# A change to a kernel

A Trainium2 kernel in raw Bass. Each change is traced through the code before it is run; then its result is given, and at the end why.

## The inputs

From the reference program:

~~~python
D_MODEL = 1024
BATCH = 1
SEQ = 512
DEPTH = 1
CHUNK = 64
Q_BLOCK = 128
SB_HEADS = 8
SB_HD = 64
SB_DIM = SB_HEADS * SB_HD
ML_HEADS = 4
ML_HD = 128
ML_DIM = ML_HEADS * ML_HD
CONV_W = 4
MEM_LEN = 256
MEM_HEADS = 4
MEM_HD = 128
MEM_DIM = MEM_HEADS * MEM_HD
N_BRANCH = 3
N_KEYS = 128
N_EXPERTS = N_KEYS * N_KEYS
PEER_HEADS = 8
PEER_QDIM = 256
PEER_HALF = PEER_QDIM // 2
PEER_TOPK = 16
PEER_BLOCK = 128
EPS = 1e-6
IN_COLS = 3 * SB_DIM + 3 * ML_DIM + 2 * ML_HEADS + ML_DIM + MEM_DIM + N_BRANCH * D_MODEL
kernel_name = "hybrid_stickbreak_mlstm_memxattn_peer"
_drawn_inputs = setup_inputs
def setup_inputs(seed: int = 0) -> dict:
    key = jax.random.key(seed)
    ks = jax.random.split(key, 26)
    def nrm(k, shape, scale):
        return jax.random.normal(k, shape, jnp.float32) * scale
    L = DEPTH
    return {
        "x": nrm(ks[0], (BATCH, SEQ, D_MODEL), 1.0),
        "mem": nrm(ks[1], (BATCH, MEM_LEN, D_MODEL), 1.0),
        "g_mix": 1.0 + nrm(ks[2], (L, D_MODEL), 0.1),
        "w_in": nrm(ks[3], (L, D_MODEL, IN_COLS), D_MODEL ** -0.5),
        "b_igate": nrm(ks[4], (L, ML_HEADS), 0.1),
        "b_fgate": 3.0 + nrm(ks[5], (L, ML_HEADS), 0.5),
        "conv_w": nrm(ks[6], (L, CONV_W, 2 * ML_DIM), 0.5),
        "conv_b": nrm(ks[7], (L, 2 * ML_DIM), 0.02),
        "ml_norm_g": 1.0 + nrm(ks[8], (L, ML_HD), 0.1),
        "mem_norm_g": 1.0 + nrm(ks[9], (L, D_MODEL), 0.1),
        "w_mem_kv": nrm(ks[10], (L, D_MODEL, 2 * MEM_DIM), D_MODEL ** -0.5),
        "q_norm_g": 1.0 + nrm(ks[11], (L, MEM_HD), 0.1),
        "k_norm_g": 1.0 + nrm(ks[12], (L, MEM_HD), 0.1),
        "w_sb_o": nrm(ks[13], (L, SB_DIM, D_MODEL), SB_DIM ** -0.5),
        "w_ml_o": nrm(ks[14], (L, ML_DIM, D_MODEL), ML_DIM ** -0.5),
        "w_mem_o": nrm(ks[15], (L, MEM_DIM, D_MODEL), MEM_DIM ** -0.5),
        "b_gate": nrm(ks[16], (L, N_BRANCH * D_MODEL), 0.1),
        "w_out": nrm(ks[17], (L, D_MODEL, D_MODEL), D_MODEL ** -0.5),
        "g_ffn": 1.0 + nrm(ks[18], (L, D_MODEL), 0.1),
        "w_peer_q": nrm(ks[19], (L, D_MODEL, PEER_HEADS * PEER_QDIM), D_MODEL ** -0.5),
        "peer_k1": nrm(ks[20], (L, PEER_HEADS, N_KEYS, PEER_HALF), PEER_HALF ** -0.5),
        "peer_k2": nrm(ks[21], (L, PEER_HEADS, N_KEYS, PEER_HALF), PEER_HALF ** -0.5),
        "peer_u": nrm(ks[22], (L, N_EXPERTS, D_MODEL), D_MODEL ** -0.5),
        "peer_v": nrm(ks[23], (L, N_EXPERTS, D_MODEL), 0.5),
    }
def setup_inputs(seed=0):
    import zlib
    import numpy as np
    out = dict(_drawn_inputs(seed))
    spreads = {}
    factors = {'b_igate': 64.0, 'conv_b': 3.348, 'q_norm_g': 3.16, 'k_norm_g': 3.259}
    for name, (base, spread) in spreads.items():
        noise = np.random.default_rng([zlib.crc32(name.encode()), seed]).standard_normal(out[name].shape)
        drawn = base * np.exp(spread * noise) if base else spread * noise
        out[name] = __import__('jax').numpy.asarray(drawn.astype(out[name].dtype))
    for name, factor in factors.items():
        out[name] = (out[name] * factor).astype(out[name].dtype)
    return out
~~~

## The kernel

This version passes the check below. Parts that the changes do not touch are left out, as marked.

~~~python
from contextlib import ExitStack
import concourse.bass as bass
import numpy as np
from concourse import mybir
F32 = mybir.dt.float32
F32R = mybir.dt.float32r
BF16 = mybir.dt.bfloat16
U32 = mybir.dt.uint32
ALU = mybir.AluOpType
ACT = mybir.ActivationFunctionType
AX = mybir.AxisListType
P = 128
T = 512
TT = T // P
D = 1024
KD = D // P
MEM = 256
MT = MEM // P
SBH, SBD = 8, 64
MLH = 4
NH = 4
HD = 128
BANK = 512
CAUSAL_AT = [0, 512, 1024, 896]
CAUSAL = 1280
EPS = 1e-6
HD_SCALE = HD ** -0.5
PH = 8
TOPK = 16
NKEYS = 128
NEG = -3.0e38
GT = 8
PAIR = 2
BLK = 32
NBLK = T // BLK
CH = 4
NCH = NKEYS // CH
# ... lines 38 to 43 stand in the diff
ITEMS = 102
PARTS = ((0, 0), (0, 1), (1, 0))
EXP_AFTER, TURN_AFTER = (10, 20, 30, 40), (20, 30, 40, 46)
C_MIX, C_MEM, C_FFN, C_BGATE, C_CONVW, C_CONVB, C_MLG, C_QG, C_KG, NCOLS = 0, 8, 16, 24, 48, 80, 88, 89, 90, 91
def at_least(eng, sem, value):
    if isinstance(value, int) and value <= 0:
        return
    eng.wait_ge(sem, value)
def build(nc, A, out, gates_dram, pre_dram, acts_dram):
    ctx = ExitStack()
    with ctx:
        def sb(name, cols, dt=F32, rows=P):
            return ctx.enter_context(nc.sbuf_tensor(name, [rows, cols], dt))
        def sem(name):
            return ctx.enter_context(nc.semaphore(name))
        ident = sb("ident", P)
        neg_tri = sb("neg_tri", P)
        neg_ones = sb("neg_ones", P)
        iota_top = sb("iota_top", TOPK)
        eps_col = sb("eps_col", 1)
        cols = sb("cols", NCOLS)
        qg_scaled = sb("qg_scaled", 1)
        bif = sb("bif", 2, rows=4)
        sums = sb("sums", 64)
        roots = sb("roots", 64)
        rstd = sb("rstd", 64)
        key_cols = sb("key_cols", 32)
        den = sb("den", 32)
        STORE = 52240
        place = {}
        def carve(name, at, size, dt=F32):
            assert at + size <= STORE, (name, at + size)
            with ExitStack() as held:
                if at:
                    held.enter_context(nc.sbuf_tensor("before_" + name, [P, at], F32))
                place[name] = held.enter_context(nc.sbuf_tensor(name, [P, size], dt))
            return place[name][:, :]
        def carve_r(name, at, size):
            return carve(name, at, size, F32R)
        xs = carve("xs", 0, 4096)
        mems = carve("mems", 4096, 2048)
        xT_r = carve_r("xT_r", 6144, 8192)
        w_raw = carve("w_raw", 14336, 4096)
        w_r = carve_r("w_r", 18432, 4096)
        projT = carve("projT", 22528, 8192)
        sb_v = carve("sb_v", 30720, 2048)
        ml_v = carve("ml_v", 32768, TT * MLH * (HD + 1))
        ml_o = carve("ml_o", 34832, 2048)
        mem_q = carve("mem_q", 36880, 2048)
        y_sbT = carve("y_sbT", 38928, 2048)
        y_mlT = carve("y_mlT", 40976, 2048)
        y_memT = carve("y_memT", 43024, 2048)
        rows = carve("rows", 40976, 4096)
        work = carve("work", 45072, 5120)
# ... lines 98 to 117 left out
        u_raw = [carve(f"uraw{s}", at, 1024) for s, at in enumerate((12288, 13312, 22528, 23552))]
        u_pairs = [carve_r(f"u_r{s}", at, 2048) for s, at in enumerate((24576, 10240, 18432, 20480))]
# ... lines 120 to 135 left out
        v_pairs = [carve_r(f"v_r{s}", at, 2048) for s, at in enumerate((28672, 30720, 32768, 24576))]
# ... lines 137 to 175 left out
        r_abs, r_f, r_lf, r_b, r_a, r_max, r_m, r_zero = (row(n) for n in range(8))
# ... lines 177 to 209 left out
        ps = ctx.enter_context(nc.psum_tensor("ps", [P, 8 * BANK], F32))
        def bank(b, n=1):
            return ps[:, b * BANK:(b + n) * BANK]
# ... lines 213 to 223 left out
        proj_out, n_out, pq_out, h_out = sem("proj_out"), sem("n_out"), sem("pq_out"), sem("h_out")
# ... lines 225 to 229 left out
        rows_made, thr_made, cols_turned, cols_out = sem("rows_made"), sem("thr_made"), sem("cols_turned"), sem("cols_out")
# ... lines 231 to 233 left out
        suffix_done, a_ready, a_masked, y_done, y_out = (
            sem("suffix_done"), sem("a_ready"), sem("a_masked"), sem("y_done"), sem("y_out"))
# ... lines 236 to 269 left out
        def _(pool):
# ... lines 271 to 310 left out
            low_ws(0, I_G + 2)
            mask_keep(0)
            low_ws(I_G + 2, 1)
            for h in range(SBH):
# ... lines 315 to 317 left out
                low_ws(I_G + 2 * h + 3, 2)
            for h in range(MLH):
                pool.wait_ge(w_ready, h + 1)
                keep_causal(lk[h % 2], False, w_masked)
                if h >= 1:
                    low_ws(I_G + 18 + h, 1)
            low_ws(I_G + 22, 4)
# ... lines 325 to 334 left out
        def _(sp):
# ... lines 336 to 345 left out
            with sp.Fori(1, (I_G + 2) // 4) as i:
                for s in range(4):
                    load_item(i * 4 + s, s)
            load_item(I_G + 2, 0)
            load_item(I_G + 3, 1)
            for m in range(24):
                load_item(I_G + m + 4, (I_G + m) % 4)
# ... lines 353 to 355 left out
            sp.wait_ge(my_done, NH)
# ... lines 357 to 448 left out
        def _(pe):
            def turn(dst, src, rows_=P):
                return pe.transpose(dst, src, ident[0:rows_, 0:rows_])
# ... lines 452 to 455 left out
                for k in range(KD):
                    if landed is not None:
                        pe.wait_ge(landed, k + 1)
                    for ww, wa in PARTS:
                        ins = pe.matmul(bank(b), wr4[:, s, ww, k * P:(k + 1) * P], act[:, wa, k, :],
                                        start=k == 0 and ww + wa == 0, stop=k == KD - 1 and ww == 1)
                ins.then_inc(item_done, 1)
            def n_item(n, s, j, b0, act, tiles, landed=None):
                take_item(n)
                for k in range(2):
                    if landed is not None:
                        pe.wait_ge(landed, (2 * j + k) // 2 + 1)
                    for t in range(tiles):
                        for ww, wa in PARTS:
                            ins = pe.matmul(bank(b0 + t), act[:, wa, 2 * j + k, t * P:(t + 1) * P],
                                            wr4[:, s, ww, k * BANK:(k + 1) * BANK],
                                            start=j == 0 and k == 0 and ww + wa == 0,
                                            stop=j == 3 and k == 1 and ww == 1, skip_group_check=True)
                ins.then_inc(item_done, 1)
            pe.wait_ge(const_set, CONSTS)
            pe.wait_ge(const_made, 3)
            pe.wait_ge(scaled, TT)
            for k in range(KD):
                for i in range(TT):
                    ins = turn(bank(k)[:, i * P:(i + 1) * P], xs3[:, i, k * P:(k + 1) * P])
                ins.then_inc(turned, 1)
            for n in range(4):
                t_item(n, n % 2, n, xr4, landed=xT_out if n == 0 else None)
            pe.wait_ge(scaled, TT + MT)
            for k in range(KD):
                for i in range(MT):
                    ins = turn(bank(4 + k // 2)[:, (k % 2 * MT + i) * P:(k % 2 * MT + i + 1) * P],
                               mems3[:, i, k * P:(k + 1) * P])
                ins.then_inc(turned, 1)
            with pe.Fori(1, I_IF // 4) as i:
                for s in range(4):
                    pe.wait_ge(proj_out, i * 4 + (s - 3))
                    t_item(i * 4 + s, s % 2, s, xr4)
            for g in range(2):
                pe.wait_ge(proj_out, I_IF - 3 + g)
                t_item(I_IF + g, g, g, xr4)
            for b in range(4):
                if b == 0:
                    pe.wait_ge(memT_out, KD)
                elif b == 1:
                    pe.wait_ge(proj_out, I_IF)
                    pe.wait_ge(rows_made, 1)
                elif b >= 2:
                    pe.wait_ge(n_out, (b - 1) * TT)
                for j in range(4):
                    n = I_N + 4 * b + j
                    n_item(n, n % 2, j, 4 * (1 - b % 2), xr4, TT)
            pe.wait_ge(n_out, 3 * TT)
            for b in range(2):
# ... lines 510 to 523 stand in the diff
                return ps[:, at:at + T - q0 * P]
            def part(buf, kt, q0=None, q1=TT):
                q0 = kt if q0 is None else q0
                return buf[:, CAUSAL_AT[kt] + (q0 - kt) * P:CAUSAL_AT[kt] + (q1 - kt) * P]
            def sb_scores(h):
                at_least(pe, a_ready, h - 1)
                r = slice(SBD * (h % 2), SBD * (h % 2) + SBD)
                for kt in range(TT):
                    ins = pe.matmul(causal(h % 2, kt), projT3[r, 4 + h // 2, kt * P:(kt + 1) * P],
                                    projT3[r, h // 2, kt * P:T], start=kt != 3, stop=False, skip_group_check=True)
                ins.then_inc(z_ready, 1)
            def sb_suffix(h):
                pe.wait_ge(keep_masked, h + 1)
                for kt in range(TT):
                    for k2 in range(kt, TT):
                        ins = pe.matmul(causal(h % 2, kt, k2), neg_tri[:, :] if k2 == kt else neg_ones[:, :],
                                        part(lk[h % 2], k2), start=False, stop=k2 == TT - 1, skip_group_check=True)
                ins.then_inc(suffix_done, 1)
            def sb_values(h):
                pe.wait_ge(a_masked, h + 1)
                at_least(pe, y_out, h - 1)
                r = slice(SBD * (h % 2), SBD * (h % 2) + SBD)
                for kt in range(TT):
                    ins = pe.matmul(bank(6)[r, kt * P:T], sb_v3[:, kt, h * SBD:(h + 1) * SBD],
                                    part(aw[h % 2], kt), start=kt == 0, stop=kt == TT - 1)
                ins.then_inc(y_done, 1)
            def gate_item(m):
                at_least(pe, pre_out, m)
                n = I_G + m
                t_item(n, n % 2, 7, xr4)
            sb_scores(0)
# ... lines 555 to 560 stand in the diff
                if h >= 1:
                    sb_values(h - 1)
                gate_item(2 * h + 2)
            sb_values(SBH - 1)
            pe.wait_ge(silu_done, 8)
            pe.wait_ge(sel_made, 2)
            pe.wait_ge(y_out, SBH)
            def ml_scores(h):
                at_least(pe, num_out, h - 1)
                at_least(pe, d_ready, h)
                pe.matmul(bank(6), sel3[:, h, :], r_max, start=True, stop=True)
                for kt in range(TT):
                    ins = pe.matmul(causal(h % 2, kt), projT3[:, 12 + h, kt * P:(kt + 1) * P],
                                    projT3[:, 8 + h, kt * P:T], start=kt != 3, stop=True, skip_group_check=True)
                ins.then_inc(s_ready, 1)
            def ml_values(h):
                pe.wait_ge(w_masked, h + 1)
                for t in range(TT):
                    at = (h % 2 * 3 + t // 2) * BANK + (t % 2) * (HD + 1)
                    for kt in range(t + 1):
                        ins = pe.matmul(ps[:, at:at + HD + 1], part(lk[h % 2], kt, t, t + 1), ml_v4[:, kt, h, :],
                                        start=kt == 0, stop=kt == t)
                ins.then_inc(num_done, 1)
            ml_scores(0)
            ml_scores(1)
            gate_item(17)
            for h in range(MLH):
                ml_values(h)
                if h + 2 < MLH:
                    ml_scores(h + 2)
                gate_item(18 + h)
            pe.wait_ge(qk_normed, 1)
            pe.wait_ge(num_out, MLH)
            for h in range(NH):
                for t in range(TT):
                    ins = turn(bank(h)[:, t * P:(t + 1) * P], mem_q3[:, t, h * HD:(h + 1) * HD])
                ins.then_inc(qkT_done, 1)
            for h in range(NH):
                for t in range(MT):
                    ins = turn(bank(4 + h // 2)[:, (h % 2 * MT + t) * P:(h % 2 * MT + t + 1) * P],
                               mem_k3[:, t, h * HD:(h + 1) * HD])
            ins.then_inc(qkT_done, 1)
            gate_item(22)
            pe.wait_ge(qkT_out, NH + 1)
            def mem_scores(h):
                at_least(pe, mexp_ready, h - 1)
                for t in range(TT):
                    at = (h % 2) * 2 * BANK + t * MEM
                    ins = pe.matmul(ps[:, at:at + MEM], mem_qT3[:, h, t * P:(t + 1) * P], mem_kT3[:, h, :],
# ... lines 610 to 620 stand in the diff
                    for t in range(TT):
# ... lines 622 to 627 stand in the diff
                    ins = pe.matmul(bank(6), mem_v3[:, m, h * HD:(h + 1) * HD], probsT[:, h % 2, m, :],
                                    start=m == 0, stop=m == MT - 1)
                ins.then_inc(my_done, 1)
            pe.wait_ge(ml_normed, 1)
            pe.wait_ge(mexp_ready, NH)
            for h in range(MLH):
                for t in range(TT):
                    ins = turn(bank(h)[:, t * P:(t + 1) * P], y_ml4[:, t, h, :])
                ins.then_inc(mlT_done, 1)
            def branch(b):
                pe.wait_ge(y_lo, b + 1)
                for i in range(4):
                    n, b0 = I_BR + i, (4 + 2 * i) % 8
                    take_item(b * 4 + n)
                    if isinstance(b, int) and b == 0:
                        pe.wait_ge(*((mpT_out, NH), (my_out, NH), (mlT_out, 2), (mlT_out, MLH))[i])
                    else:
                        pe.wait_ge(br_used, b * 8 + (2 * i - 6))
                    for e in range(2):
                        for k in range(4):
                            for ww, wa in PARTS:
                                at = (wa * 4 + k) * T
                                act = y_r[:, at:at + T] if isinstance(b, int) else y_r[:, bass.ds(b * 8 * T + at, T)]
                                ins = pe.matmul(bank(b0 + e), wr4[:, n % 2, ww, (e * 4 + k) * P:(e * 4 + k + 1) * P],
                                                act, start=k == 0 and ww + wa == 0, stop=k == 3 and ww == 1)
                    ins.then_inc(item_done, 1)
            branch(0)
            with pe.Fori(1, 3) as b:
                branch(b)
            pe.wait_ge(gated, 24)
            for b in range(2):
                for j in range(4):
                    n = I_OUT + 4 * b + j
                    n_item(n, n % 2, j, 4 * b, gr4, TT, landed=m_lo if b == 0 else None)
            pe.wait_ge(h_normed, 1)
            for k in range(KD):
                for i in range(TT):
                    ins = turn(bank(k)[:, i * P:(i + 1) * P], hs3[:, i, k * P:(k + 1) * P])
                ins.then_inc(hT_done, 1)
            def key_scores(g, s):
                pe.wait_ge(pq_out, g + 1)
                at_least(pe, score_out, g - 1)
                for t in range(TT):
                    ins = pe.matmul(bank(4 + s % 2)[:, t * P:(t + 1) * P], qryT3[:, s, t * P:(t + 1) * P],
                                    keysT3[:, g, :] if isinstance(g, int) else keysT[:, bass.ds(g * NKEYS, NKEYS)],
                                    start=True, stop=True)
                ins.then_inc(score_done, 1)
            pe.wait_ge(keys_in, 16)
            for n in range(4):
                if n:
                    pe.wait_ge(hT_out, n + 1)
                t_item(I_PQ + n, n % 2, n, hr4, landed=hT_out if n == 0 else None)
                if n:
                    key_scores(n - 1, n - 1)
# ... lines 682 to 687 left out
            def turn_lists(t):
                pe.wait_ge(list_ready, t + 1)
                at_least(pe, list_out, t)
                for n in range(3):
                    ins = turn(bank(2)[:, n * P:(n + 1) * P], lists[t % 2].out[:, n, :])
# ... lines 693 to 723 left out
            def gate_group(g, s):
                pe.wait_ge(oh_ready, g + 1)
                at_least(pe, gate_out, g - 1)
                for q in range(GT):
                    for w in range(2):
                        at = (2 + 4 * s) * BANK + q * P
                        ins = pe.matmul(ps[:, at:at + P], ohb[:, 3 * s, q // PAIR, :, q % PAIR],
# ... lines 731 to 733 left out
            def gate_blocks(j):
                for i in range(16):
                    gate_group(j * 16 + i, i % 2)
                    at, end = 12 * i, 12 * i + 12
                    while at < end:
                        m = at // 16
                        upto = min(end, 16 * m + 16)
                        up(j * PER_BLOCK + (N_TOP + m), m % 4, at - 16 * m, upto - 16 * m)
                        at = upto
# ... lines 743 to 761 left out
        def _(act):
# ... lines 763 to 802 left out
            link(act.activation(r_abs, r_abs, ACT.Exp, scale=-1.0))
            act.activation(r_abs, r_abs, ACT.Ln, bias=1.0).then_inc(if_ln, 1)
            for b in range(4):
                for j in range(4):
                    n = I_N + 4 * b + j + 2
                    high_w(n, n % 4)
                    if j >= 2:
                        g = 2 * b + j - 2
                        act.wait_ge(conv_done, g + 1)
                        act.activation(projT3[:, 8 + g, :], conv_out[:, g % 2, :], ACT.Silu).then_inc(silu_done, 1)
            for n in range(I_KV + 2, I_G + 2):
                high_w(n, n % 4)
            act.wait_ge(n_out, 3 * TT)
            act.activation(ml_o, ml_o, ACT.Sigmoid).then_inc(sig_o, 1)
            act.wait_ge(rows_made, 1)
            act.activation(r_m, r_m, ACT.Exp, scale=-1.0).then_inc(thr_made, 1)
            act.wait_ge(qk_squared, 1)
            act.activation(roots[:, S_Q:S_ML], sums[:, S_Q:S_ML], ACT.Sqrt, bias=eps_col[:, :],
                           scale=1.0 / HD).then_inc(qk_rooted, 1)
            def region(s):
                return ps[:, s * 3 * BANK:s * 3 * BANK + CAUSAL]
            def ln_part(h):
                act.wait_ge(z_ready, h + 1)
                at_least(act, suffix_done, h - 1)
                link(act.activation(lk[h % 2], region(h % 2), ACT.Abs))
                link(act.activation(lk[h % 2], lk[h % 2], ACT.Exp, scale=-1.0))
                act.activation(lk[h % 2], lk[h % 2], ACT.Ln, bias=1.0).then_inc(ln_ready, 1)
            def high_ws(*ns):
                for n in ns:
                    high_w(n, n % 4)
            ln_part(0)
            high_ws(I_G + 2)
            for h in range(SBH):
                act.wait_ge(suffix_done, h + 1)
                at_least(act, y_done, h - 1)
                act.activation(aw[h % 2], region(h % 2), ACT.Exp).then_inc(a_ready, 1)
                if h + 1 < SBH:
                    ln_part(h + 1)
                high_ws(I_G + 2 * h + 3, I_G + 2 * h + 4)
            for h in range(MLH):
                act.wait_ge(d_ready, h + 1)
                act.activation(lk[h % 2], lk[h % 2], ACT.Exp, scale=-1.0).then_inc(e_ready, 1)
                if h >= 1:
                    high_ws(I_G + 18 + h)
            high_ws(I_G + 22, I_G + 23)
            act.wait_ge(ml_squared, 1)
            act.activation(roots[:, S_ML:S_H], sums[:, S_ML:S_H], ACT.Sqrt, bias=eps_col[:, :],
                           scale=1.0 / HD).then_inc(ml_rooted, 1)
            act.wait_ge(qk_normed, 1)
            for h in range(NH):
                act.wait_ge(qkT_done, h + 1)
                act.activation(mem_qT3[:, h, :], bank(h), ACT.Copy, scale=qg_scaled[:, 0:1]).then_inc(qkT_out, 1)
            act.wait_ge(qkT_done, NH + 1)
            act.activation(mem_kT, bank(4, 2), ACT.Copy, scale=cols[:, C_KG:C_KG + 1]).then_inc(qkT_out, 1)
# ... lines 857 to 863 stand in the diff
                    at = (h % 2) * 2 * BANK + t * MEM
                    d = 8 + (h % 2) * 4 + t
# ... lines 866 to 877 stand in the diff
            act.wait_ge(mlT_out, MLH)
            act.activation(y_r[:, 4096:6144], y_mlT, ACT.Copy).then_inc(y_hi, 1)
            act.wait_ge(my_out, NH)
            act.wait_ge(y_lo, 2)
            act.activation(y_r[:, 8192:10240], y_memT, ACT.Copy).then_inc(y_hi, 1)
            with act.Fori(0, 3) as b:
                for i in range(4):
                    act.wait_ge(pre_back[i], b * 16 + 16)
                    act.activation(gate_s3[:, i, :], gate_s3[:, i, :], ACT.Sigmoid).then_inc(sig_done, 1)
                    high_w(b * 4 + (I_BR + i + 2), (I_BR + i + 2) % 4)
            act.wait_ge(gated, 24)
            for q in range(4):
                act.activation(merged_r[:, q * D:(q + 1) * D], mergedT[:, q * D:(q + 1) * D], ACT.Copy).then_inc(m_hi, 1)
            for n in range(I_OUT + 2, I_PQ + 2):
                high_w(n, n % 4)
            for t in range(TT):
                act.wait_ge(h_out, TT + t + 1)
                link(act.activation(junk, h3[:, t, :], ACT.Square, accum_out=sums[:, S_H + t:S_H + t + 1]))
            act.activation(roots[:, S_H:S_H + TT], sums[:, S_H:S_H + TT], ACT.Sqrt, bias=eps_col[:, :],
                           scale=1.0 / D).then_inc(h_rooted, 1)
            for k in range(KD):
                act.wait_ge(hT_done, k + 1)
                g_ = cols[:, C_FFN + k:C_FFN + k + 1]
                act.activation(hr4[:, 0, k, :], bank(k), ACT.Copy, scale=g_).then_inc(hT_hi, 1)
            def score_copy(g, s):
                act.wait_ge(score_done, g + 1)
                at_least(act, score_used, g - 1)
                act.activation(sc3[:, s % 2, :], bank(4 + s % 2), ACT.Copy).then_inc(score_out, 1)
            def queries(i, last=False):
                for s in range(4):
                    act.wait_ge(item_done, i * 4 + (I_PQ + s + 1))
                    at_least(act, score_done, i * 4 + (s - 3))
                    act.activation(qryT3[:, s, :], bank(s), ACT.Copy).then_inc(pq_out, 1)
                    if not last or s < 2:
                        high_w(i * 4 + (I_PQ + s + 2), (I_PQ + s + 2) % 4)
                    if not (isinstance(i, int) and i == 0 and s == 0):
                        score_copy(i * 4 + (s - 1), s - 1)
            queries(0)
            with act.Fori(1, 3) as i:
                queries(i)
            def high_u(n, s):
                act.wait_ge(u_in[s], (n - s) * 4 + 16 if isinstance(n, int) else n * 4 + (16 - 4 * s))
                at_least(act, u_done, n - 3)
                act.activation(u2[s][:, 0, :], u_raw[s], ACT.Copy, scale=KEEP).then_inc(u_hi, 1)
            def gelu(n, s):
                act.wait_ge(u_done, n + 1)
                if not isinstance(n, int) or n >= 4:
                    act.wait_ge(act_stored[s], (n - s) * 4 if isinstance(n, int) else n * 4 - 4 * s)
                act.activation(as3[:, s, :], bank(s % 2), ACT.Gelu).then_inc(gelu_done, 1)
            queries(3, last=True)
            high_u(0, 0)
            score_copy(15, 15)
            def gate_exp(t):
                act.wait_ge(cand_top, t + 1)
# ... lines 932 to 978 left out
        def _(dve):
# ... lines 980 to 1003 left out
                src = bank(4 + k // 2)[:, k % 2 * MEM:(k % 2 + 1) * MEM]
                dve.tensor_scalar(mr4[:, 0, k, :], src, g_, None, ALU.mult).then_inc(memT_hi, 1)
                dve.wait_ge(memT_hi, k + 1)
                dve.scalar_tensor_tensor(out=mr4[:, 1, k, :], in0=src, scalar=g_,
                                         in1=mr4[:, 0, k, :].bitcast(F32), op0=ALU.mult,
                                         op1=ALU.subtract).then_inc(memT_out, 1)
            def conv(g):
                dve.wait_ge(proj_out, 8 + g + 1)
                at_least(dve, silu_done, g - 1)
                x_, y_ = projT3[:, 8 + g, :], conv_out[:, g % 2, :]
                w = [cols[:, C_CONVW + g * 4 + k:C_CONVW + g * 4 + k + 1] for k in range(4)]
                link(dve.tensor_scalar(y_, x_, w[3], cols[:, C_CONVB + g:C_CONVB + g + 1], ALU.mult, ALU.add))
                for k in range(3):
                    lag = 3 - k
                    ins = dve.scalar_tensor_tensor(out=y_[:, lag:T], in0=x_[:, 0:T - lag], scalar=w[k],
                                                   in1=y_[:, lag:T], op0=ALU.mult, op1=ALU.add)
                    if k < 2:
                        link(ins)
                ins.then_inc(conv_done, 1)
            dve.wait_ge(if_ln, 1)
            dve.memset(r_zero, 0.0)
            link(dve.tensor_scalar(r_f, bank(1)[0:4, :], bif[:, 1:2], 0.0, ALU.add, ALU.min))
            link(dve.tensor_tensor(r_lf, r_f, r_abs, ALU.subtract))
            link(dve.tensor_tensor_scan(r_b, r_lf, r_zero, 0.0, ALU.add, ALU.add))
            link(dve.scalar_tensor_tensor(out=r_a, in0=bank(0)[0:4, :], scalar=bif[:, 0:1], in1=r_b,
                                          op0=ALU.add, op1=ALU.subtract))
            link(dve.tensor_tensor_scan(r_max, r_a, r_a, 0.0, ALU.max, ALU.max))
            dve.tensor_tensor(r_m, r_b, r_max, ALU.add).then_inc(rows_made, 1)
            natural = [sb_v3, None, ml_o3, mem_q3]
            for b in range(4):
                conv(2 * b)
                conv(2 * b + 1)
                dve.wait_ge(item_done, I_N + 4 * b + 4)
                for t in range(TT):
                    src = bank(4 * (1 - b % 2) + t)
                    if b == 1:
                        ins = dve.tensor_copy(ml_v4[:, t, :, 0:HD], src.rearrange("p (h c) -> p h c", c=HD))
                    else:
                        ins = dve.tensor_copy(natural[b][:, t, :], src)
                    ins.then_inc(n_out, 1)
            for t in range(TT):
                dve.wait_ge(item_done, I_KV + 4 * (t // MT) + 4)
                dst = mem_k3 if t < MT else mem_v3
                dve.tensor_copy(dst[:, t % MT, :], bank(4 + t)).then_inc(n_out, 1)
            dve.wait_ge(n_out, 5 * TT)
            dve.tensor_tensor(qk_squares[:, 0:2048], mem_q, mem_q, ALU.mult)
            link(dve.tensor_tensor(qk_squares[:, 2048:3072], mem_k, mem_k, ALU.mult))
            dve.tensor_reduce(sums[:, S_Q:S_ML], qk_squares.rearrange("p (g c) -> p g c", c=HD), AX.X,
                              ALU.add).then_inc(qk_squared, 1)
            dve.wait_ge(qk_rooted, 1)
            link(dve.reciprocal(rstd[:, S_Q:S_ML], roots[:, S_Q:S_ML]))
            def spread(col, n, m):
                return col.unsqueeze(2).broadcast_to([P, n, m])
            q_ = mem_q.rearrange("p (g c) -> p g c", c=HD)
# ... lines 1058 to 1065 stand in the diff
                dve.wait_ge(ln_ready, h + 1)
                dve.scalar_tensor_tensor(out=lk[h % 2], in0=region(h % 2), scalar=0.0, in1=lk[h % 2],
                                         op0=ALU.max, op1=ALU.add).then_inc(keep_ready, 1)
            def take_y(h):
                r = slice(SBD * (h % 2), SBD * (h % 2) + SBD)
                dve.wait_ge(y_done, h + 1)
                dve.tensor_copy(yT[0][r, h // 2, :], bank(6)[r, :]).then_inc(y_out, 1)
            def take_gate(m):
                dve.wait_ge(item_done, I_G + m + 1)
                at_least(dve, pre_stored[m % 2], m // 2 * 16)
                dve.tensor_scalar(pre_stage[:, (m % 2) * T:(m % 2 + 1) * T], bank(7),
                                  cols[:, C_BGATE + m:C_BGATE + m + 1], None, ALU.add).then_inc(pre_out, 1)
# ... lines 1078 to 1083 stand in the diff
                if h >= 1:
                    take_y(h - 1)
                take_gate(2 * h + 2)
            take_y(SBH - 1)
            def decay(h):
                dve.wait_ge(s_ready, h + 1)
                at_least(dve, num_done, h - 1)
                for kt in range(TT):
                    ins = dve.tensor_scalar(lk[h % 2][:, CAUSAL_AT[kt]:CAUSAL_AT[kt] + T - kt * P],
                                            bank(6)[:, kt * P:T],
                                            key_cols[:, kt * 4 + h:kt * 4 + h + 1], 0.0, ALU.subtract, ALU.max)
                ins.then_inc(d_ready, 1)
            def weigh(h):
                dve.wait_ge(e_ready, h + 1)
                dve.scalar_tensor_tensor(out=lk[h % 2], in0=region(h % 2), scalar=HD_SCALE, in1=lk[h % 2],
                                         op0=ALU.mult, op1=ALU.mult).then_inc(w_ready, 1)
            def divide(h):
                dve.wait_ge(num_done, h + 1)
                base = h % 2 * 3 * BANK
                d_ = ps[:, base:base + 2 * BANK].rearrange("p (a b) -> p a b", b=BANK)[:, :, HD:2 * HD + 2:HD + 1]
                m_ = key_cols[:, 16 + h:32:4].rearrange("p (a b) -> p a b", b=2)
                o_ = den[:, 0:4].rearrange("p (a b) -> p a b", b=2)
                link(dve.scalar_tensor_tensor(out=o_, in0=d_, scalar=-1.0, in1=m_, op0=ALU.mult, op1=ALU.max))
                link(dve.tensor_tensor(o_, o_, d_, ALU.max))
                link(dve.reciprocal(den[:, 4:8], den[:, 0:4]))
                for t in range(TT):
                    at = (h % 2 * 3 + t // 2) * BANK + (t % 2) * (HD + 1)
                    ins = dve.tensor_scalar(y_ml4[:, t, h, :], ps[:, at:at + HD], den[:, 4 + t:5 + t], None, ALU.mult)
                ins.then_inc(num_out, 1)
            decay(0)
            decay(1)
            weigh(0)
            weigh(1)
            take_gate(17)
            for h in range(MLH):
                divide(h)
                if h + 2 < MLH:
                    decay(h + 2)
                    weigh(h + 2)
                take_gate(18 + h)
            dve.wait_ge(num_out, MLH)
            link(dve.tensor_tensor(squares, y_ml, y_ml, ALU.mult))
            dve.tensor_reduce(sums[:, S_ML:S_H], squares.rearrange("p (g c) -> p g c", c=HD), AX.X,
                              ALU.add).then_inc(ml_squared, 1)
            dve.wait_ge(ml_rooted, 1)
            link(dve.reciprocal(rstd[:, S_ML:S_H], roots[:, S_ML:S_H]))
            y_ = y_ml.rearrange("p (g c) -> p g c", c=HD)
            link(dve.tensor_tensor(y_, y_, spread(rstd[:, S_ML:S_H], 16, HD), ALU.mult))
            dve.wait_ge(sig_o, 1)
            dve.tensor_tensor(y_ml, y_ml, ml_o, ALU.mult).then_inc(ml_normed, 1)
# ... lines 1134 to 1152 stand in the diff
                                  y_r[:, b * 4096:b * 4096 + 2048].bitcast(F32), ALU.subtract).then_inc(y_lo, 1)
            dve.wait_ge(m_zero, 1)
            with dve.Fori(0, 3) as b:
                for i in range(4):
                    dve.wait_ge(item_done, b * 4 + (I_BR + i + 1))
                    dve.wait_ge(sig_done, b * 4 + (i + 1))
                    for e in range(2):
                        g = 2 * i + e
                        g_, m_ = gate_s3[:, i, e * T:(e + 1) * T], mergedT3[:, g, :]
                        dve.tensor_tensor(g_, bank((4 + g) % 8), g_, ALU.mult).then_inc(br_used, 1)
                    for e in range(2):
                        g = 2 * i + e
                        g_, m_ = gate_s3[:, i, e * T:(e + 1) * T], mergedT3[:, g, :]
                        dve.wait_ge(br_used, b * 8 + (g + 1))
                        dve.tensor_tensor(m_, m_, g_, ALU.add).then_inc(gated, 1)
            for q in range(4):
                dve.wait_ge(m_hi, q + 1)
                dve.tensor_tensor(merged_r[:, 4096 + q * D:4096 + (q + 1) * D], mergedT[:, q * D:(q + 1) * D],
                                  merged_r[:, q * D:(q + 1) * D].bitcast(F32), ALU.subtract).then_inc(m_lo, 1)
            dve.wait_ge(xa_in, 16)
            for b in range(2):
                dve.wait_ge(item_done, I_OUT + 4 * b + 4)
                for t in range(TT):
                    c_ = slice(b * BANK, (b + 1) * BANK)
                    dve.tensor_tensor(h3[:, t, c_], bank(4 * b + t), xa3[:, t, c_], ALU.add).then_inc(h_out, 1)
            dve.wait_ge(h_rooted, 1)
            link(dve.reciprocal(rstd[:, S_H:S_H + TT], roots[:, S_H:S_H + TT]))
            for t in range(TT):
                ins = dve.tensor_scalar(hs3[:, t, :], h3[:, t, :], rstd[:, S_H + t:S_H + t + 1], None, ALU.mult)
            ins.then_inc(h_normed, 1)
            for k in range(KD):
                g_ = cols[:, C_FFN + k:C_FFN + k + 1]
                dve.wait_ge(hT_hi, k + 1)
                dve.scalar_tensor_tensor(out=hr4[:, 1, k, :], in0=bank(k), scalar=g_, in1=hr4[:, 0, k, :].bitcast(F32),
                                         op0=ALU.mult, op1=ALU.subtract).then_inc(hT_out, 1)
            for k in range(KD):
                dve.wait_ge(hT_out, k + 1)
                dve.scalar_tensor_tensor(out=x2[:, k, :], in0=hr4[:, 1, k, :].bitcast(F32), scalar=SPREAD,
                                         in1=hr4[:, 0, k, :].bitcast(F32), op0=ALU.mult,
                                         op1=ALU.add).then_inc(x2_made, 1)
            def top16(vals, idx, width, src, src2):
                n = len(vals)
                def at(x, g):
                    return x[:, g * width:(g + 1) * width]
                for g in range(n):
                    ins = dve.max(vals[g][:, 0:8], at(src, g))
                link(ins)
                for g in range(n):
                    dve.max_index(idx[g][:, 0:8], vals[g][:, 0:8], at(src, g))
                    ins = dve.match_replace(at(src2, g), vals[g][:, 0:8], at(src, g), NEG)
                link(ins)
                for g in range(n):
                    ins = dve.max(vals[g][:, 8:16], at(src2, g))
                link(ins)
                for g in range(n):
                    ins = dve.max_index(idx[g][:, 8:16], vals[g][:, 8:16], at(src2, g))
# ... lines 1209 to 1384 left out
~~~

## The check

Each version is built for the chip and then run in the instruction-level simulator with its race detector on. The run must end, and the outputs must be finite and agree with the reference within bounds. A version can fail by a data race, a semaphore race, a deadlock, NaN or inf, wrong values, a read of memory that it has not written, or a refusal by the build. The simulator fills memory that was never written with NaN and refuses most reads of bytes that still belong to an earlier tile. The race detector takes semaphore waits and drains, with what follows from them, as order. Queue order serves between TensorE's matmuls and transposes, except in the row-tile case below; on another engine it does not order a compute instruction's write after an earlier compute instruction's read, whatever the distance. It also counts as data races, when nothing orders them, two engines on one PSUM bank and 32-partition quadrant, reads included; two matmuls from different row tiles of one tiling mode into one bank and quadrant; and two Pool instructions in which different Q7 cores both read or both write the same 16 partitions, the cores being counted from each operand's start partition. A wait on an engine's compute instruction covers its earlier compute instructions. Most reads of SBUF or PSUM bytes last written under another tensor's name are refused, padding included.

## Change 1, to the kernel above

~~~diff
--- before.py
+++ after.py
@@ -38,6 +38,7 @@
 RING, N_PRE = 0, NKEYS
 N_TOP, PER_BLOCK = 48, 12
 N_GATE = N_TOP + PER_BLOCK * (NBLK // 4)
+ROWS_AT = 2
 SPREAD = 128.0
 KEEP = 1.0 - 1.0 / SPREAD
 I_T, I_IF, I_N, I_KV, I_G, I_BR, I_OUT, I_PQ = 0, 16, 18, 34, 42, 66, 78, 86
@@ -510,14 +511,14 @@
                 for j in range(4):
                     n = I_KV + 4 * b + j
                     n_item(n, n % 2, j, 4 + MT * b, mr4, MT)
-            pe.wait_ge(thr_made, 1)
-            pe.wait_ge(n_out, 4 * TT)
-            for i, r in enumerate((r_a, r_m)):
-                for t in range(TT):
-                    ins = turn(bank(2)[:, (i * TT + t) * 4:(i * TT + t) * 4 + 4], r[:, t * P:(t + 1) * P], 4)
-            ins.then_inc(cols_turned, 1)
-            pe.wait_ge(cols_out, 1)
             pe.wait_ge(n_out, 5 * TT)
+            def turn_rows():
+                pe.wait_ge(thr_made, 1)
+                for i, r in enumerate((r_a, r_m)):
+                    for t in range(TT):
+                        at = 256 + (i * TT + t) * 4
+                        ins = turn(bank(2)[:, at:at + 4], r[:, t * P:(t + 1) * P], 4)
+                ins.then_inc(cols_turned, 1)
             def causal(s, kt, q0=None):
                 q0 = kt if q0 is None else q0
                 at = s * 3 * BANK + CAUSAL_AT[kt] + (q0 - kt) * P
@@ -555,6 +556,10 @@
             gate_item(0)
             for h in range(SBH):
                 sb_suffix(h)
+                if h == ROWS_AT:
+                    turn_rows()
+                elif h == ROWS_AT + 1:
+                    pe.wait_ge(cols_out, 1)
                 if h + 1 < SBH:
                     sb_scores(h + 1)
                 gate_item(2 * h + 1)
@@ -610,11 +615,9 @@
                                     start=True, stop=True)
                 ins.then_inc(ms_ready, 1)
             mem_scores(0)
+            mem_scores(1)
+            gate_item(23)
             for h in range(NH):
-                if h + 1 < NH:
-                    mem_scores(h + 1)
-                if h == 0:
-                    gate_item(23)
                 pe.wait_ge(mp_ready, h + 1)
                 at_least(pe, mpT_out, h)
                 for m in range(MT):
@@ -622,6 +625,8 @@
                         ins = turn(bank(4 + m)[:, t * P:(t + 1) * P],
                                    probs[h % 2][:, t * MEM + m * P:t * MEM + (m + 1) * P])
                 ins.then_inc(mpT_done, 1)
+                if h + 2 < NH:
+                    mem_scores(h + 2)
                 pe.wait_ge(mpT_out, h + 1)
                 at_least(pe, my_out, h)
                 for m in range(MT):
@@ -857,7 +862,7 @@
             act.wait_ge(y_out, SBH)
             act.activation(y_r[:, 0:2048], y_sbT, ACT.Copy).then_inc(y_hi, 1)
             high_ws(I_G + 24)
-            for h in range(NH):
+            def mem_exp(h):
                 act.wait_ge(mmax_ready, h + 1)
                 at_least(act, mpT_done, h - 1)
                 for t in range(TT):
@@ -866,12 +871,16 @@
                     ins = act.activation(probs[h % 2][:, t * MEM:(t + 1) * MEM], ps[:, at:at + MEM], ACT.Exp,
                                          bias=den[:, (h % 2) * 4 + t:(h % 2) * 4 + t + 1], accum_out=den[:, d:d + 1])
                 ins.then_inc(mexp_ready, 1)
+            mem_exp(0)
+            mem_exp(1)
+            high_ws(I_G + 25)
+            for h in range(NH):
                 act.wait_ge(mpT_done, h + 1)
                 at_least(act, my_done, h - 1)
                 act.activation(probsT[:, h % 2, :, :], bank(4, 2).rearrange("p (m t) -> p m t", t=T),
                                ACT.Copy).then_inc(mpT_out, 1)
-                if h == 0:
-                    high_ws(I_G + 25)
+                if h + 2 < NH:
+                    mem_exp(h + 2)
             for h in range(MLH):
                 act.wait_ge(mlT_done, h + 1)
                 act.activation(yT[1][:, h, :], bank(h), ACT.Copy, scale=cols[:, C_MLG:C_MLG + 1]).then_inc(mlT_out, 1)
@@ -1058,8 +1067,6 @@
             k_ = mem_k.rearrange("p (g c) -> p g c", c=HD)
             dve.tensor_tensor(q_, q_, spread(rstd[:, S_Q:S_K], 16, HD), ALU.mult)
             dve.tensor_tensor(k_, k_, spread(rstd[:, S_K:S_ML], 8, HD), ALU.mult).then_inc(qk_normed, 1)
-            dve.wait_ge(cols_turned, 1)
-            dve.tensor_copy(key_cols[:, :], bank(2)[:, 0:32]).then_inc(cols_out, 1)
             def region(s):
                 return ps[:, s * 3 * BANK:s * 3 * BANK + CAUSAL]
             def keep(h):
@@ -1078,6 +1085,9 @@
             keep(0)
             take_gate(0)
             for h in range(SBH):
+                if h == ROWS_AT:
+                    dve.wait_ge(cols_turned, 1)
+                    dve.tensor_copy(key_cols[:, :], bank(2)[:, 256:288]).then_inc(cols_out, 1)
                 take_gate(2 * h + 1)
                 if h + 1 < SBH:
                     keep(h + 1)
@@ -1134,19 +1144,29 @@
             take_gate(22)
             dve.wait_ge(y_hi, 1)
             dve.tensor_tensor(y_r[:, 2048:4096], y_sbT, y_r[:, 0:2048].bitcast(F32), ALU.subtract).then_inc(y_lo, 1)
-            for h in range(NH):
+            def mem_max(h):
                 n4 = (h % 2) * 4
                 dve.wait_ge(ms_ready, h + 1)
                 dve.tensor_reduce(den[:, n4:n4 + 4], ps[:, (h % 2) * 2 * BANK:(h % 2 + 1) * 2 * BANK].rearrange(
                     "p (t m) -> p t m", m=MEM), AX.X, ALU.max, negate=True).then_inc(mmax_ready, 1)
-                if h == 0:
-                    take_gate(23)
+            def mem_share(h):
+                n4 = (h % 2) * 4
                 dve.wait_ge(mexp_ready, h + 1)
                 link(dve.reciprocal(den[:, 16 + n4:20 + n4], den[:, 8 + n4:12 + n4]))
                 p_ = probs[h % 2].rearrange("p (t m) -> p t m", m=MEM)
                 dve.tensor_tensor(p_, p_, spread(den[:, 16 + n4:20 + n4], 4, MEM), ALU.mult).then_inc(mp_ready, 1)
+            mem_max(0)
+            mem_max(1)
+            mem_share(0)
+            mem_share(1)
+            take_gate(23)
+            for h in range(NH):
+                if h + 2 < NH:
+                    mem_max(h + 2)
                 dve.wait_ge(my_done, h + 1)
                 dve.tensor_copy(yT[2][:, h, :], bank(6)).then_inc(my_out, 1)
+                if h + 2 < NH:
+                    mem_share(h + 2)
             for b in (1, 2):
                 dve.wait_ge(y_hi, b + 1)
                 dve.tensor_tensor(y_r[:, b * 4096 + 2048:(b + 1) * 4096], (y_sbT, y_mlT, y_memT)[b],
~~~

### Trace

**Step 1. Hunks in order.**
- `ROWS_AT = 2`: a constant.
- PE: the early turning of `r_a`, `r_m` into `bank(2)[0:32]`, with its waits on `thr_made`, `n_out` 4*TT and `cols_out`, becomes `turn_rows()`, writing `bank(2)` columns 256..287.
- PE head loop: `turn_rows()` after `sb_suffix(2)`; `pe.wait_ge(cols_out, 1)` after `sb_suffix(3)`.
- PE memory branch: `mem_scores(0)`, `(1)`, `gate_item(23)` first; `mem_scores(h+2)` after the `probs` transposes. Banks 0-3.
- ACT: `mem_exp(h)` split out, two ahead; `high_ws(I_G + 25)` moved.
- DVE: the `key_cols` copy moves to h == 2 and reads `bank(2)[:, 256:288]`.
- DVE: `mem_max`, `mem_share` split and issued ahead; `take_gate(23)` moved.

**Step 2. Which columns of bank 2 are in use?** `region(s)` is `ps[:, s*3*BANK : s*3*BANK + CAUSAL]`. For s = 0 it covers 0..1279: bank 0, bank 1, and columns 0..255 of bank 2. For s = 1 it covers 1536..2815: banks 3, 4 and half of 5. The turned rows take ps columns 1280..1311, past the scores. No bytes overlap, but bank 2 is shared with region(0).

**Step 3. Do the transposes spoil an open accumulation?** A `start=True` write clears the bits of the whole bank in the quadrants written. At h = 2, `sb_suffix(2)` has just issued its last matmul, `causal(0, 2)` with `stop`. The next writer of bank 2 scores is `sb_scores(4)` with `start=kt != 3`, true for kt = 2. The data stays and no later accumulation depends on the bits. Values are safe.

**Step 4. Is bank 2 free of other engines while PE transposes?** At h = 2, PE issues:
- `sb_suffix(2)`: waits `keep_masked` >= 3, its last matmul raises `suffix_done` to 3.
- `turn_rows()`: `pe.wait_ge(thr_made, 1)`, then eight transposes `turn(bank(2)[:, at:at + 4], r[:, t*P:(t+1)*P], 4)`. Each output is [128, 4], so all four quadrants of bank 2.

ACT at h = 2 issues `act.wait_ge(suffix_done, 3)`, `at_least(act, y_done, 1)`, then `act.activation(aw[0], region(0), ACT.Exp).then_inc(a_ready, 1)`. That reads ps 0..1279, including bank 2 columns 0..255 on all partitions.

Does anything order these two? `thr_made` is raised by ACT's `activation(r_m, ...)` before the head loop, long before this Exp. The transposes wait on nothing later from ACT. The most recent `a_ready` wait on PE is in `sb_scores(2)`, `at_least(pe, a_ready, 1)`, covering h = 0 only. `keep_masked` >= 3 follows from ln_part(2), not from the Exp of head 2. In the other direction, the Exp waits only for `suffix_done` 3, raised before the transposes, and `y_done` 1, from `sb_values(0)`, also earlier. No path exists either way. The PSUM page of the Trainium skill says that different addresses in one bank and quadrant still collide, and the check counts that as a data race.

**Step 5. The DVE copy beside the same Exp.** DVE at h = 2: `dve.wait_ge(cols_turned, 1)`, then `tensor_copy(key_cols, bank(2)[:, 256:288])`. Its earlier wait in `keep(2)` is `ln_ready` 3; `take_gate(4)` rests on `item_done`; `take_y(0)` on `y_done` 1. None implies `a_ready` 3. So DVE's read of bank 2 and ACT's read of bank 2 are unordered as well, and reads against reads count. Before the change, the turning finished with `pe.wait_ge(cols_out, 1)` ahead of all scores, so neither pair could exist.

**Step 6. Can the new waits deadlock?** DVE reaches its `cols_turned` wait after `keep(2)` and `take_gate(4)`. PE needs `keep(2)` for `sb_suffix(2)`, and `gate_item(4)` needs `pre_out` 4, from `take_gate(3)`. Both are earlier on DVE, so PE reaches `turn_rows`. PE then issues `sb_scores(3)`, `gate_item(5)`, `sb_values(1)`, `gate_item(6)` (`pre_out` 6, from `take_gate(5)`, after the copy), `sb_suffix(3)`, and waits `cols_out`. All satisfiable. That wait precedes `sb_scores(4)`, so the DVE copy is safe from the next bank 2 write. `key_cols` is first read in `decay`, later on DVE.

**Step 7. Removed waits.** `n_out` 4*TT is implied by the kept `pe.wait_ge(n_out, 5 * TT)`. `cols_out` no longer guards `sb_scores(0)`, but bank 2 holds nothing turned then, and `n_out` 3*TT covered its previous reader.

**Step 8. Memory branch.** `mem_scores(0)` uses banks 0-1 and `mem_scores(1)` banks 2-3, both after `qkT_out` 5. `mem_scores(2)` waits `mexp_ready` 1, which follows `mmax_ready` 1, so both readers of banks 0-1 are done. `mem_max(2)` rewrites `den[0:4]` after `ms_ready` 3, which follows exp(0). `mem_exp(2)` waits `mpT_done` 1, which follows `mp_ready` 1; `probs[0]` and `den[8:12]` are free by then. `mem_share(2)` rewrites `den[16:20]` after `mexp_ready` 3, which transitively covers share(0). For the last head, PE issues `mem_scores(3)` after the head-1 transposes, DVE `mem_max(3)` before its `my_done` 2 wait, and ACT `mem_exp(3)` after `mpT_out` 2. Nothing circles.

**Step 9. Item 23 and the ring.** `gate_item(23)` needs `high_w(I_G+23)`, issued before the branch, and `pre_out` 23, from `take_gate(22)`, before `mem_max(0)`. `take_gate(23)` behind `mem_share(1)` needs `mexp_ready` 2, which needs `mem_scores(1)`, ahead on PE. `high_ws(I_G + 25)` follows `mem_exp(1)`; the body of `high_w` is left out, but PE reaches item 23 without needing item 25.

**Step 10. Weighing.** The memory reorder holds on the printed waits, and values and progress hold around the turned rows. The fault is bank 2 at h = 2: PE transposes, and then the DVE copy, run unordered with ACT's Exp over `region(0)`. The missing order is a property of the waits on every schedule and comes before the memory branch. The forecast is a data race reported as a PSUM bank conflict.

Verdict before the run: it fails with a data race (chance of passing: 4 in 100).

### Result

The version failed with a data race.

~~~text
PsumBankConflict: PSUM bank conflict (core 0): Activation READ(ps) and the earlier PE WRITE(ps) both use PSUM bank 2, partitions 0-31, and nothing orders them: the earlier instruction is PE instruction #1134 and engine Activation is only synchronized with PE instructions through #1126.
Prior Instruction I-2566 :  PE Matmult out=[dt.float32@ps_set+1308:[[4096, 128], [1, 4]]] in=[dt.float32@ident_set:[[128, 4], [1, 4]], dt.float32@rows_set+3456:[[4096, 4], [1, 128]]] start_tensor_calc=True stop_tensor_calc=True is_transpose=True tile_size=(32, 128) tile_position=(0, 0)  update:S[cols_turned]++1
Current Instruction I-7288 : ACT Activation wait:S[y_done]>=1 out=[dt.float32@work_set+2560:[[5120, 128], [1, 1280]]] in=[dt.float32@ps_set:[[4096, 128], [1, 1280]], 0, 1, 0] func=ActivationFunctionType.Exp  update:S[a_ready]++1
~~~

## Trying a fix

Step 4 found this fault: ACT's Exp reading ps 0..1279 into `aw[0]` (I-7288) and PE's transpose to ps+1308 (I-2566) share bank 2. PE must wait for `a_ready` 3 before transposing, which also orders step 5's DVE copy through `cols_turned`.

~~~diff
--- before.py
+++ after.py
@@ -515,4 +515,5 @@
             def turn_rows():
                 pe.wait_ge(thr_made, 1)
+                pe.wait_ge(a_ready, ROWS_AT + 1)
                 for i, r in enumerate((r_a, r_m)):
                     for t in range(TT):
~~~

The Exp of head 2 now ends before the transposes, and the copy follows them. ACT's next read of bank 2, in `ln_part(4)`, waits for scores that PE issues after `cols_out`. The Exp needs only `suffix_done` 3 and `y_done` 1, both raised by earlier PE work, so no cycle shows. Left-out `high_w` waits likely need no item beyond `gate_item(4)`. A reuse of the rows' bytes or a hidden fault in the memory branch remains possible. Chance of passing: 88 in 100.

The patched version passed the check.

The pass confirms that the Exp pair was the fault; DVE's copy was not reported alone, and the patched version was not run on a chip. The patch cures it. "PE must wait" is too strong: a wait on ACT for `cols_out` before head 2's Exp would order both pairs too, untested. The overlap of the transposes, `sb_scores(3)`, `gate_item(5)`, `sb_values(1)` and `gate_item(6)` with head 2's Exp is given up. Turning after `sb_suffix(3)` is another place, untested: its wait for `keep_masked` 4 follows `ln_part(3)`, which ACT runs after that Exp. The DVE copy would move to h == 3, and `cols_out` would still be awaited before `sb_scores(4)`. What the forecast says of `high_w` rests on left-out lines.

## Why change 1 failed

The rule, in the check and on the PSUM page of the Trainium skill, is that two engines may not use one bank and quadrant at once, whatever the addresses.

In the kernel before change 1, the transposes also used `bank(2)`, but `cols_out` was awaited before `sb_scores(0)`, so no head's Exp could run beside them.

A chip would be harmed whenever the accesses overlap: the skill page gives PSUM_COLLISION, status 1004 and mostly wrong data for colliding reads. No chip run was made.

The trace in hindsight. The forecast was right. Step 4 decided it, naming the transposes against head 2's Exp.

Step 3 is false in "its last matmul, `causal(0, 2)`": the last is kt = 3, k2 = 3, `causal(0, 3, 3)`, in bank 1.

Step 7 is false in "`n_out` 3*TT covered its previous reader": b = 3 also fills banks 0 to 3, so bank 2's last reader is covered by `n_out` 4*TT = 16, implied by the kept wait for 20.

Step 5's DVE pair follows from the code but was not reported; the patched version orders it too, since the copy waits for transposes that now follow the Exp. Step 9 leaves `high_w` open as unprinted. The patched version keeps the memory reorder, so the simulator accepts it.

To carry over. When a PSUM scratch write moves into the unused columns of a bank in a pipelined loop, list every access by another engine to that bank and quadrant that may still be in flight, from the same trip or a neighbouring one. Check that waits order each pair, directly or through other engines, since disjoint columns do not separate them.
